# A change to a kernel

A Trainium2 kernel in raw Bass. Each change is traced through the code before it is run; then its result is given, and at the end why.

## The inputs

From the reference program:

~~~python
D_MODEL = 1024
BATCH = 1
SEQ = 256
DEPTH = 2
HEAD_DIM = 64
N_Q_HEADS = 8
N_KV_HEADS = 2
GQA_GROUP = N_Q_HEADS // N_KV_HEADS
ATTN_WIDTH = N_Q_HEADS * HEAD_DIM
KV_WIDTH = N_KV_HEADS * HEAD_DIM
QKV_COLS = ATTN_WIDTH + 2 * KV_WIDTH
CONV_WIDTH = D_MODEL - ATTN_WIDTH
IN_COLS = QKV_COLS + 3 * CONV_WIDTH
D_FF = 2752
BLOCK = 128
WINDOW = 128
N_BUCKETS = 32
MAX_DISTANCE = 128
GRID_W = 64
ROPE_THETA = 10000.0
SHORT_K = 3
HYENA_EMB = 33
HYENA_FILTER_WIDTH = 64
HYENA_MIN_DECAY = math.log(1e-2) / 0.3
HYENA_MAX_DECAY = math.log(1e-2) / 1.5
EPS = 1e-6
NEG_INF = -1e30
N_EVEN = (DEPTH + 1) // 2
N_ODD = DEPTH // 2
DEPTH_2 = 1
MEM_LEN = 256
LRU_WIDTH = 512
LRU_BLOCKS = 8
LRU_BLOCK = LRU_WIDTH // LRU_BLOCKS
CONV_WIDTH_2 = 4
LRU_C = 8.0
MLA_HEADS = 8
QK_NOPE = 64
QK_ROPE = 32
QK_HEAD = QK_NOPE + QK_ROPE
V_DIM = 64
Q_LORA = 256
KV_LORA = 128
MLA_WIDTH = MLA_HEADS * V_DIM
Q_BLOCK = 128
MIX_WIDTH = LRU_WIDTH + MLA_WIDTH
OFF_Y = LRU_WIDTH
MEM_HEADS = 4
def setup_inputs(seed=0):
    out = dict(first_inputs(seed))
    for name, value in second_inputs(seed + 1).items():
        if name != "x":
            out[name + "_2"] = value
    return out
def setup_inputs(seed=0):
    import zlib
    import numpy as np
    out = dict(_drawn_inputs(seed))
    spreads = {}
    factors = {'rel_table': 3.23,
     'norm_g': 3.282,
     'a_qk_g': 8.0,
     'a_sink': 8.0,
     'b_conv_b': 7.248,
     'c_qk_g': 8.0,
     'd_conv_b': 4.168,
     'd_f_b1': 4.389,
     'd_f_b2': 4.673,
     'd_f_b3': 3.906,
     'd_f_freq': 7.364,
     'lru_b_a_2': 64.0,
     'lru_b_i_2': 64.0,
     'q_a_norm_2': 2.679,
     'mla_q_norm_2': 3.827,
     'mla_k_norm_2': 2.885,
     'mem_attn_norm_2': 8.0,
     'mem_norm_2': 8.0,
     'mem_q_norm_2': 8.0,
     'mem_k_norm_2': 8.0,
     'ffn_conv_b_2': 64.0,
     'lru_conv_b_2': 3.65,
     'lru_out_norm_2': 4.334,
     'mla_out_norm_2': 4.944,
     'ffn_norm_2': 8.0}
    for name, (base, spread) in spreads.items():
        noise = np.random.default_rng([zlib.crc32(name.encode()), seed]).standard_normal(out[name].shape)
        drawn = base * np.exp(spread * noise) if base else spread * noise
        out[name] = __import__('jax').numpy.asarray(drawn.astype(out[name].dtype))
    for name, factor in factors.items():
        out[name] = (out[name] * factor).astype(out[name].dtype)
    return out
~~~

## The kernel

This version passes the check below. Parts that the changes do not touch are left out, as marked.

~~~python
import math
import numpy as np
import concourse.bass as bass
from concourse import mybir
ACT = mybir.ActivationFunctionType
ALU = mybir.AluOpType
AXX = mybir.AxisListType.X
F32 = mybir.dt.float32
F32R = mybir.dt.float32r
I32 = mybir.dt.int32
P = 128
S = 256
D = 1024
KD = D // P
HD = 64
# ... lines 16 to 23 stand in the diff
PADL, PADR = 3, 3
PW = S + PADL + PADR
NPROJ = 19
# ... lines 27 to 32 left out
def columns(spec):
    at, out = 0, {}
    for name, n in spec:
        out[name] = (at, n)
# ... lines 37 to 43 stand in the diff
    ("lru_norm", 4), ("mla_norm", 4), ("mem_attn_norm", 8), ("mem_norm", 8), ("memq_norm", 1),
    ("memk_norm", 1), ("ffn_norm", 8), ("fconv_w", 3 * 2 * NFF), ("fconv_b", 2 * NFF),
    ("eps", 1), ("inv", 1), ("halfpi", 1)])
CONST, N_CONST = columns([
    ("ones", P), ("ident", P), ("ind2", 8 * 16), ("ind1", 8 * 16), ("indt", 8 * P), ("swap", P), ("swap96", P), ("krsel", P),
    ("cf", 2 * S), ("sf", 2 * S), ("ci", 2 * S), ("si", 2 * S), ("cos", S), ("sin", S)])
# ... lines 50 to 65 stand in the diff
    def ffn(f):
        for c in range(NFF + 1):
            names = [("w1", f, c), ("w3", f, c)] if c < NFF else []
            names += [("w2", f, c - 1)] if c > 0 else []
            items.append((("ffn", f, c), UNIT * len(names)))
            units.extend((n, ("ffn", f, c), UNIT * k) for k, n in enumerate(names))
            if c in MODS_OF.get(f, {}):
                items.append((("mod", MODS_OF[f][c]), ITEM))
# ... lines 74 to 91 left out
ITEMS, UNITS = stream_plan()
# ... lines 93 to 106 left out
class Signals:
    def __init__(self, nc, known):
        self.nc, self.known, self.now, self.sems, self.found = nc, known, {}, {}, {}
# ... lines 110 to 113 left out
    def mark(self, family, *key, n=1):
        self.now[family] = self.now.get(family, 0) + n
        assert (family, key) not in self.found, (family, key)
        self.found[family, key] = self.now[family]
        return self.sem(family), n
    def at(self, family, *key):
# ... lines 120 to 126 stand in the diff
        return nc.alloc_sbuf_tensor(name, [P, cols], dt)
    ring = sb("ring", RING * ITEM)
    WH = sb("WH", PARTS * UNIT, F32R)
    WL = sb("WL", PARTS * UNIT, F32R)
    par, con = sb("par", N_PARAM), sb("con", N_CONST)
    def chunks(name, n, dt=F32):
        return sb(name, n * S, dt)[:, :].rearrange("p (c t) -> p c t", t=S)
# ... lines 134 to 146 stand in the diff
    hstd, hrstd = sb("hstd", S), sb("hrstd", S)
    att = sb("att", ITEM)
    pr = att[:, 0:1024].rearrange("p (a q k) -> p a q k", a=2, q=2)
    pt = att[:, 1024:2048].rearrange("p (a k q) -> p a k q", a=2, k=2)
    V = att[:, 2048:3072].rearrange("p (t n) -> p t n", t=2)
    small = sb("small", 25)
    rates = sb("rates", 48)
# ... lines 154 to 169 stand in the diff
        return par[0:rows, a:a + n]
    def cst(name, i=0, n=None, rows=P):
        a, w = CONST[name]
# ... lines 173 to 179 stand in the diff
    ones = cst("ones")
    ident = cst("ident")
    def slot(name):
        i = PLACE[name] % RING
        return ring[:, i * ITEM:i * ITEM + COLS[name]]
    def landed(name):
        if name[0] == "mod":
            k = MOD_SLOT[name[1]]
# ... lines 188 to 199 stand in the diff
        last = {}
        for u, (_, item, _) in enumerate(UNITS):
            if item == name:
                last[low_engine(u)] = (f"low_{low_engine(u)}", u)
        return list(last.values())
    def unit_used(u):
        name = UNITS[u][0]
        if name[0] in ("w1", "w3", "w2"):
            if name[0] == "w2" and name[2] == NFF - 1:
                return "ffn_out", name[1], KD - 1
# ... lines 210 to 215 left out
    def raw(u):
        _, item, col = UNITS[u]
        return slot(item)[:, col:col + UNIT]
    def part(which, u, k, m=P):
# ... lines 220 to 268 left out
    def head_sq(k, j):
        N = HEADS[k]
# ... lines 271 to 329 left out
    def att_read(a, c):
        return ("mixed" if a == "m" else "low_att"), a, c
    ROPE_ORDER = {"c": (4, 0, 5, 1, 2, 3), "mq": range(8), "mk": range(8)}
    CONV_BANK = (3, 2, 0, 3)
    with nc.Block() as block:
# ... lines 335 to 376 stand in the diff
                    sp.dma_start(memt, mem_d).then_inc(*mark("mem_in", n=16))
            for m in range(KD):
                sp.wait_ge(*at("x_added", "ffn4", m))
                sp.dma_start(out_d[:, m, :], X[:, m, :]).then_inc(*mark("out_stored", m, n=16))
            sp.wait_ge(*at("out_stored", KD - 1))
        @block.tensor
        def _(pe):
            reader = {}
            def take(b, *who):
# ... lines 386 to 408 stand in the diff
            def norm_pair(k, l):
                take(6, "stat_root", l)
# ... lines 411 to 415 left out
            def norm_sum_chunk(k, c):
                n = NORMS[k]["n"]
                pe.wait_ge(*at("squared", k, c))
                last = pe.matmul(norm_stat(k), ones, norm_sq(k, c), start=(c == 0), stop=(c == n - 1))
                if c == n - 1:
                    last.then_inc(*mark("stat_sum", k))
            def norm_follows(k):
                def between(j):
                    if j == 2:
                        take(6, "stat_root", k)
                    norm_sum_chunk(k, j - 2)
                return between
            def norm_end(k, first):
# ... lines 429 to 435 stand in the diff
                    b = bank[4 + c % 2]
                    take(4 + c % 2, *(("g32", f, c) if f < 4 else ("up_padded", c)))
                    if c == 0:
                        return first_up(b)
                    for a, u in enumerate(up_units(f, c)):
                        o = b[:, a * S:(a + 1) * S]
                        pe.wait_ge(*at("high", u))
                        for k in range(KD):
# ... lines 444 to 467 left out
                def down(c):
# ... lines 469 to 494 left out
                    for m in range(KD):
# ... lines 496 to 498 left out
                for c in range(NFF + 1):
                    if c < NFF:
# ... lines 501 to 508 stand in the diff
                        pe.matmul(bank[6][0:8, :], bst("rel_table", 32), bst("onehot", 32), start=True, stop=True)\
                            .then_inc(*mark("line_sum"))
                    if f == 2:
                        filter_step(c)
            def filter_step(c):
                if c in (2, 4, 6):
                    i = c // 2 - 1
                    take(6, "net_arg", i)
# ... lines 517 to 572 left out
            def head_sum(k):
                N = HEADS[k]
# ... lines 575 to 581 left out
            def head_spread(k):
                N = HEADS[k]
# ... lines 584 to 599 left out
            def attention(a, waits, between=lambda h: None):
                A = ATT[a]
# ... lines 602 to 611 left out
                def attend(h):
# ... lines 613 to 616 left out
                    pe.wait_ge(*at("turned", a, h))
# ... lines 618 to 623 left out
                for h in range(n):
# ... lines 625 to 633 left out
                        scores(h + 2)
                    if h > 0:
# ... lines 636 to 652 stand in the diff
                        head_spread(a)
                proj(f"win{l}", *norm_parts(("sub", l, 1)), between=between)
                if l == 0:
                    attention("a", lambda h: [("head_normed", "a", 5)])
                else:
                    for t in range(2):
                        take(4 + t, "z_copied", t)
# ... lines 660 to 704 left out
            pe.wait_ge(*landed(("mla", 0)))
# ... lines 706 to 711 left out
            pe.wait_ge(*landed(("lru", 0)))
# ... lines 713 to 764 left out
        def _(act):
            rstd_read, hstd_read = [], []
            sq_read, cursor = [], [0, 0]
            def split_to(last):
                while cursor[0] <= min(last, len(UNITS) - 1):
                    u = cursor[0]
                    act.wait_ge(*landed(UNITS[u][1]))
# ... lines 772 to 775 left out
            def load_table(func):
                act.activation(small[:, 24:25], prm("eps"), func).then_inc(*mark("table", cursor[1]))
# ... lines 778 to 783 left out
            def begin_squares(k):
                N = NORMS[k]
# ... lines 786 to 792 left out
            def root(k):
                N = NORMS[k]
# ... lines 795 to 802 left out
            def highs(k):
                N = NORMS[k]
                for c in range(N["n"]):
                    act.wait_ge(*at("scaled", k, c))
                    o = XH[:, N["at"] + c, :]
                    if N["shift"] is None:
                        ins = act.activation(o, norm_sq(k, c), ACT.Copy)
                    else:
                        ins = act.activation(o, norm_sq(k, c), ACT.Identity, bias=N["shift"][:, c:c + 1])
                    ins.then_inc(*mark("norm_high", k, c))
            def norm(k, waits):
                load_table(ACT.Sqrt)
                squares(k, waits)
                root(k)
                highs(k)
# ... lines 818 to 828 left out
            def ffn(f):
# ... lines 830 to 861 left out
            def filter_step(c):
# ... lines 863 to 866 left out
                if c in (12, 13):
# ... lines 868 to 871 left out
                    ins = act.activation(sq_f[:, a], h_dec[:, a], ACT.Square)
                    if a == 1:
                        ins.then_inc(*mark("filter_squared"))
                        sq_read.append(("knorm_sum",))
                if c == 16:
                    act.wait_ge(*at("knorm_sum"))
                    act.activation(knorm[:, 4:8], bank[6][:, 0:4], ACT.Sqrt, bias=prm("eps")).then_inc(*mark("knorm_root"))
                if 17 <= c < 21:
                    a, f = (c - 17) // 2, (c - 17) % 2
                    act.wait_ge(*at("spectrum_sum", a, f))
                    act.activation(KF[:, a, f, :], bank[6 + f], ACT.Copy).then_inc(*mark("spectrum", a, f))
# ... lines 883 to 912 left out
            def head_squares(k, waits):
                N = HEADS[k]
# ... lines 915 to 932 left out
            def attention(a, between=lambda h: None):
                A = ATT[a]
                n = len(A["heads"])
                def exps(h):
# ... lines 937 to 939 left out
                    if A["sink"]:
                        act.activation(small[:, 8 + 2 * (h % 2):10 + 2 * (h % 2)], small[:, 2 * (h % 2):2 * (h % 2) + 2],
                                       ACT.Exp, bias=prm("sink", h)).then_inc(*mark("sink_exped", a, h))
                    for t in range(2):
                        src = sc[:, h % 2, t, :] if A["sink"] else bank[4 + h % 2][:, t * S:(t + 1) * S]
                        last = act.activation(pr[:, h % 2, t, :], src, ACT.Exp, bias=small[:, 2 * (h % 2) + t:2 * (h % 2) + t + 1],
                                              scale=1.0 if A["sink"] else A["scale"],
                                              accum_out=small[:, 4 + 2 * (h % 2) + t:5 + 2 * (h % 2) + t])
# ... lines 948 to 956 left out
                for h in range(n):
# ... lines 958 to 962 left out
                    act.activation(pt[:, h % 2, :, :], bank[6 + h % 2].rearrange("p (u q) -> p u q", u=2), ACT.Copy)\
                        .then_inc(*mark("turned", a, h))
                    if h > 0:
                        leave(h - 1)
# ... lines 967 to 973 stand in the diff
                norm(("sub", l, 1), added(f"ffn{2 * l}"))
                name, a = f"win{l}", "ac"[l]
# ... lines 976 to 997 left out
            def gates(d):
                for g in range(2):
                    for c in range(4):
                        act.wait_ge(*at("lru_product", d, g, c))
                        act.activation(LRU[d]["R" if g == 0 else "I"][:, c, :], bank[c][:, 0:S], ACT.Sigmoid,
                                       bias=prm("l_ba" if g == 0 else "l_bi", 4 * d + c)).then_inc(*mark("lru_gate", d, g, c))
# ... lines 1004 to 1081 left out
        def _(pool):
            steps = [0]
            def step(ins):
                steps[0] += 1
                ins.then_inc(*mark("pool_step", steps[0]))
                pool.wait_ge(*at("pool_step", steps[0]))
            def pool_conv(o, t, src, first, taps, w, b, done):
                tap = lambda k: src[:, first + k:first + k + S]
                ins = pool.tensor_scalar(o, tap(0), w(0), b, ALU.mult, ALU.add)
                for k in range(1, taps):
                    step(ins)
                    step(pool.tensor_scalar(t, tap(k), w(k), None, ALU.mult))
                    ins = pool.tensor_tensor(o, o, t, ALU.add)
                ins.then_inc(*mark(*done))
                pool.wait_ge(*at(*done))
            for u, (name, _, _) in enumerate(UNITS):
# ... lines 1098 to 1127 left out
                        step(pool.tensor_tensor(h, h, LRU[1]["I"][:, c, :], ALU.add))
                        pool.tensor_tensor(gel[:, c, :], gel[:, c, :], h, ALU.mult).then_inc(*mark("lru_out", c))
                if name == ("w2", 2, 12):
                    pool.wait_ge(*at("filter_squared"))
                    pool.tensor_tensor(sq_f[:, 0], sq_f[:, 0], sq_f[:, 1], ALU.add).then_inc(*mark("filter_both"))
                    pool.wait_ge(*at("filter_both"))
                    pool.tensor_tensor(sq_f[:, 0, 0], sq_f[:, 0, 0], sq_f[:, 0, 1], ALU.add).then_inc(*mark("filter_power"))
        @block.vector
        def _(dve):
            steps, cursor = [0], [0]
            def link(ins):
                steps[0] += 1
                ins.then_inc(*mark("dve_step", steps[0]))
                dve.wait_ge(*at("dve_step", steps[0]))
# ... lines 1142 to 1155 left out
            def norm(k, between=None):
                norm_root(k)
                norm_parts_of(k, between)
            def norm_root(k):
                dve.wait_ge(*at("stat_root", k))
                link(dve.reciprocal(norm_rstd(k), norm_rstd(k)))
            def norm_parts_of(k, between=None):
                N = NORMS[k]
# ... lines 1164 to 1171 left out
            def norm_scale(k, chunks):
                N = NORMS[k]
# ... lines 1174 to 1177 left out
            def norm_lows(k):
                N = NORMS[k]
                for c in range(N["n"]):
                    dve.wait_ge(*at("norm_high", k, c))
                    sq, xl, xh = norm_sq(k, c), XL[:, N["at"] + c, :], XH[:, N["at"] + c, :].bitcast(F32)
                    if N["shift"] is None:
                        ins = dve.tensor_tensor(xl, sq, xh, ALU.subtract)
# ... lines 1185 to 1214 stand in the diff
                else:
                    ins = dve.scalar_tensor_tensor(X[:, m, :], src, gate[:, m:m + 1], X[:, m, :], ALU.mult, ALU.add)
                ins.then_inc(*mark("x_added", stage, m))
            def conv(o, src, first, taps, w, b, last=None):
                tap = lambda k: src[:, first + k:first + k + S]
                link(dve.tensor_scalar(o, tap(0), w(0), b, ALU.mult, ALU.add))
                for k in range(1, taps):
                    ins = dve.scalar_tensor_tensor(o, tap(k), w(k), o, ALU.mult, ALU.add)
                    if k < taps - 1 or last is None:
                        link(ins)
# ... lines 1225 to 1231 stand in the diff
                    dve.memset(small[:, 0:1], 0.0).then_inc(*mark("gu_pads"))
                for c in range(NFF):
                    if f == 4:
# ... lines 1235 to 1237 left out
                        for a in range(2):
                            col = a * NFF + c
                            conv(guc[:, c % 2, a, :], gu[:, c % 2, a, :], 0, 3, lambda k: prm("fconv_w", 2 * NFF * k + col),
# ... lines 1241 to 1251 left out
                    if c >= 2:
                        dve.wait_ge(*at("ffn_down", f, c - 2))
                    link(dve.tensor_copy(GH[:, c % 2, :], G32))
# ... lines 1255 to 1272 stand in the diff
                gate = None
                if f < 4:
                    dve.wait_ge(*at("ada_gate", f // 2, 2 * (f % 2)))
                    gate = adav[:, 3 * (f // 2) + 2 * (f % 2), 1, :]
                for m in range(KD):
                    dve.wait_ge(*at("ffn_out", f, m | 1))
                    add_x(f"ffn{f}", m, bank[m // 2][:, (m % 2) * S:(m % 2 + 1) * S], gate)
            def start_step(c):
                if c == 9:
                    dve.wait_ge(*at("line_sum"))
                    dve.wait_ge(*at("bias_in"))
                    dve.tensor_tensor(line, bank[6][0:8, :], bst("mask", 8), ALU.add).then_inc(*mark("line_ready"))
# ... lines 1285 to 1310 left out
            def filter_step(c):
# ... lines 1312 to 1319 left out
                if 8 <= c < 12:
                    a, t = (c - 8) // 2, c % 2
                    dve.wait_ge(*at("filter", a, t))
                    ins = dve.tensor_tensor(h_dec[:, a, t, :], bank[6 + t], fst("decay", 512 * t, 512), ALU.mult)
                    if a == 1 and t == 0:
                        link(ins)
                        ins = dve.memset(h_dec[0:1, 1, 0, :], 0.0)
                    ins.then_inc(*mark("decayed", a, t))
# ... lines 1328 to 1354 left out
            def split_conv(l, c):
                dve.tensor_copy(XH[:, 4 + c, :], MIX[:, 4 + c, :]).then_inc(*mark("high_conv", l, c))
                dve.wait_ge(*at("high_conv", l, c))
                dve.tensor_tensor(XL[:, 4 + c, :], MIX[:, 4 + c, :], XH[:, 4 + c, :].bitcast(F32), ALU.subtract)\
                    .then_inc(*mark("low_conv", l, c))
# ... lines 1360 to 1363 left out
            def head_scale(k):
                N = HEADS[k]
# ... lines 1366 to 1369 left out
            def rope(k):
                cos, sin, _, r = ROPES[k]
                order = ROPE_ORDER[k]
                for i, j in enumerate(order):
# ... lines 1374 to 1384 left out
                    dve.tensor_tensor(s, s, t, ALU.add).then_inc(*mark("rotated", k, j))
            def attention(a, between=lambda h: None):
                A = ATT[a]
# ... lines 1388 to 1391 left out
                def maxima(h):
                    dve.wait_ge(*at("scores", a, h))
                    if h >= 2:
                        dve.wait_ge(*at("exped", a, h - 2))
                    mx = small[:, 12 + 2 * (h % 2):14 + 2 * (h % 2)]
# ... lines 1397 to 1403 stand in the diff
                        ins = dve.tensor_scalar(neg(h), mx, prm("sink", h), -1.0, ALU.max, ALU.mult)
                    else:
                        link(dve.tensor_reduce(mx, bank[4 + h % 2].rearrange("p (q k) -> p q k", q=2), AXX, ALU.max))
                        ins = dve.tensor_scalar(neg(h), mx, -A["scale"], None, ALU.mult)
                    ins.then_inc(*mark("negmax", a, h))
                def low(c):
# ... lines 1410 to 1412 left out
                    dve.tensor_tensor(XL[:, c, :], bank[c % 4][:, 0:S], XH[:, c, :].bitcast(F32), ALU.subtract)\
                        .then_inc(*mark("low_att", a, c))
# ... lines 1415 to 1430 left out
                if per == 1:
                    low(n - 2)
# ... lines 1433 to 1447 stand in the diff
                else:
                    norm(("sub", 1, 0))
                ffn(2 * l)
                norm(("sub", l, 1))
                name = f"win{l}"
                if l == 0:
                    dve.wait_ge(*at("line_out"))
                    def gated_conv(j):
# ... lines 1456 to 1458 left out
                        link(dve.tensor_tensor(PR[:, 11 + c, body], PR[:, 11 + c, body], PR[:, j, body], ALU.mult))
                        o = MIX[:, 4 + c, :]
# ... lines 1461 to 1470 stand in the diff
                            head_scale("a")
                        if j >= 17:
# ... lines 1473 to 1482 left out
                else:
# ... lines 1484 to 1503 left out
                    def convolved(h):
                        if h < 2:
# ... lines 1506 to 1515 left out
                            dve.tensor_tensor(Y[:, 1, h, :], Y[:, 1, h, :], YT, ALU.add).then_inc(*mark("spectra_mult", h))
                        elif 3 <= h < 7:
# ... lines 1518 to 1521 left out
                            dve.scalar_tensor_tensor(X1[:, c, :], bank[CONV_BANK[c]][:, 0:S], knorm[:, c:c + 1],
                                                     X1[:, c, :], ALU.mult, ALU.add).then_inc(*mark("convolved", c))
# ... lines 1524 to 1548 left out
                link(dve.tensor_tensor(L["I"], L["I"], L["X"], ALU.mult))
# ... lines 1550 to 1559 left out
            for d in range(2):
# ... lines 1561 to 1563 left out
                dve.scalar_tensor_tensor(L["R"], L["X"], 1.0, L["R"], ALU.add, ALU.mult).then_inc(*mark("lru_var", d))
            head_scale("mk")
            rope("mk")
            def states(h):
                if 1 <= h < 5:
# ... lines 1569 to 1571 left out
                    for c in (2 * ((h - 1) % 2), 2 * ((h - 1) % 2) + 1):
# ... lines 1573 to 1575 left out
                        dve.tensor_tensor_scan(h_, a_, b_, 0.0, ALU.mult, ALU.add).then_inc(*mark("lru_state", d, c))
# ... lines 1577 to 1612 left out
def put(out, table, name, value, i=0):
    value = np.asarray(value)
    a = table[name][0] + i
    out[:value.shape[0], a:a + value.shape[1]] = value
def constants():
    con = np.zeros((P, N_CONST), np.float32)
    bi, fi = np.zeros((32, N_BIAS), np.float32), np.zeros((P, N_FILTER), np.float32)
# ... lines 1620 to 1648 left out
    rows = (np.arange(P) % 64) // 2
    put(con, CONST, "cos", np.cos(ang.astype(np.float64)).T[rows])
    put(con, CONST, "sin", np.sin(ang.astype(np.float64)).T[rows])
# ... lines 1652 to 1655 left out
    put(fi, FILTER, "z", z.T)
    deltas = np.abs(np.linspace(math.log(1e-2) / 0.3, math.log(1e-2) / 1.5, 512, dtype=np.float32))
    put(fi, FILTER, "decay", tiled(np.exp(-tt * deltas)))
# ... lines 1659 to 1668 stand in the diff
def chunked(w, k=P, m=P):
    return w.reshape(w.shape[0] // k, k, w.shape[1] // m, m).transpose(1, 2, 0, 3)
def padded(w, rows, cols):
    return np.pad(w, ((0, rows - w.shape[0]), (0, cols - w.shape[1])))
def lay_out(i):
# ... lines 1674 to 1680 stand in the diff
        for k, what in enumerate(("qg", "kg")):
            put_p(f"{n}_{what}", np.tile(f[src][0, k], 2)[:, None])
    put_p("sink", np.tile(f["a_sink"][0], (P, 1)))
# ... lines 1684 to 1694 left out
    put_p("mq_norm", f["mla_q_norm_2"].T)
    put_p("mk_norm", f["mla_k_norm_2"].T)
    put_p("eps", np.full((P, 1), EPS))
    put_p("halfpi", np.full((P, 1), math.pi / 2))
    inv = np.float32(10000.0) ** (-np.arange(0, 32, 2, dtype=np.float32) / np.float32(32))
    put_p("inv", np.concatenate([np.zeros(64, np.float32), inv, inv])[:, None])
    con, bi, fi = constants()
    put(bi, BIAS, "rel_table", f["rel_table"])
    for k in range(4):
# ... lines 1704 to 1712 stand in the diff
        c = padded(w2, F, D).reshape(NFF, P, D)
        for j in range(NFF + 1):
            rows = [a[:, j].reshape(P, -1), b[:, j].reshape(P, -1)] if j < NFF else []
            blocks["ffn", n, j] = np.concatenate(rows + ([c[j - 1]] if j else []), 1)
    def proj(name, w, per=3):
        a = chunked(w)
        for k in range(0, a.shape[1], per):
            blocks[name, k // per] = a[:, k:k + per]
# ... lines 1721 to 1743 left out
    blocks["wmv", 0], blocks["wmv", 1] = wv[:, :ITEM], wv[:, ITEM:]
    proj("wmq", f["w_mem_q_2"][0])
    proj("wmo", f["w_mem_o_2"][0], 6)
    ffn(4, f["w_up_2"][0][:, :NFF * P], f["w_up_2"][0][:, NFF * P:], f["w_down_2"][0])
    stream = np.zeros((len(ITEMS), P, ITEM), np.float32)
    for k, (name, n) in enumerate(ITEMS):
# ... lines 1750 to 1763 stand in the diff
        known = build(nc, *args, out, known)
    r = run_bass_kernel_spmd(nc, [{f"in_{n}": a for n, a in arrays.items()}], core_ids=[0])
    got = r.results[0]["out"]
    return np.ascontiguousarray(got.transpose(1, 0, 2).reshape(D, S).T)[None]
~~~

## The check

Each version is built for the chip and then run in the instruction-level simulator with its race detector on. The run must end, and the outputs must be finite and agree with the reference within bounds. A version can fail by a data race, a semaphore race, a deadlock, NaN or inf, wrong values, a read of memory that it has not written, or a refusal by the build. The simulator fills memory that was never written with NaN and refuses most reads of bytes that still belong to an earlier tile. The race detector takes semaphore waits and drains, with what follows from them, as order. Queue order serves between TensorE's matmuls and transposes, except in the row-tile case below; on another engine it does not order a compute instruction's write after an earlier compute instruction's read, whatever the distance. It also counts as data races, when nothing orders them, two engines on one PSUM bank and 32-partition quadrant, reads included; two matmuls from different row tiles of one tiling mode into one bank and quadrant; and two Pool instructions in which different Q7 cores both read or both write the same 16 partitions, the cores being counted from each operand's start partition. A wait on an engine's compute instruction covers its earlier compute instructions. Most reads of SBUF or PSUM bytes last written under another tensor's name are refused, padding included.

## Change 1, to the kernel above

~~~diff
--- before.py
+++ after.py
@@ -16,8 +16,8 @@
 NFF = 22
 UNIT = 8 * P
 ITEM = 3 * UNIT
-MOD_COLS = ITEM // KD
-MOD_ITEMS = 9 * D // MOD_COLS
+MOD_ROWS = ITEM // D
+MOD_ITEMS = 9 * D // (MOD_ROWS * P)
 RING = 3
 PARTS = 4
 HEAD_MODS = 6
@@ -37,7 +37,7 @@
         at += n
     return out, at
 PARAM, N_PARAM = columns([
-    ("c", 8), ("b_mod", 144), ("norm_g", 48), ("a_qg", 1), ("a_kg", 1), ("c_qg", 1), ("c_kg", 1),
+    ("b_mod", 144), ("norm_g", 48), ("a_qg", 1), ("a_kg", 1), ("c_qg", 1), ("c_kg", 1),
     ("sink", 8), ("bconv_w", 12), ("bconv_b", 4), ("dconv_w", 36), ("dconv_b", 12), ("skip", 4),
     ("f_b", 3), ("f_freq", 1), ("attn_norm", 8), ("lconv_w", 32), ("lconv_b", 8), ("l_ba", 8),
     ("l_bi", 8), ("l_lam", 8), ("qa_norm", 2), ("kva_norm", 1), ("mq_norm", 1), ("mk_norm", 1),
@@ -50,16 +50,25 @@
 BIAS, N_BIAS = columns([("rel_table", 8), ("onehot", 512), ("mask", 512)])
 FILTER, N_FILTER = columns([("z", S), ("w1", 64), ("w2", 64), ("w3", 64), ("w4", 1024), ("decay", 2 * 512)])
 def mod_plan():
-    slot = {i: i % 4 for i in range(20)}
+    slot = {i: i for i in range(HEAD_MODS)}
+    slot.update({i: i % 4 for i in range(HEAD_MODS, 20)})
     slot.update({20: 0, 21: 1})
-    slot.update({i: i % 4 for i in range(22, 36)})
-    slot.update({i: 2 + i % 2 for i in range(36, 48)})
-    ffns = {}
-    for f, (a, b) in enumerate([(HEAD_MODS, 20), (22, 36), (36, 48)]):
+    slot.update({i: i % 4 for i in range(22, 34)})
+    slot.update({i: 2 + i % 2 for i in range(34, 48)})
+    ffns, rows = {}, {}
+    for f, (a, b, late) in enumerate([(HEAD_MODS, 20, 1), (22, 34, 1), (34, 46, 0), (46, 48, 2)]):
         n = b - a
         ffns[f] = {(k * (NFF - 1)) // n: a + k for k in range(n)}
-    return slot, ffns, {3: 20, 6: 21}
-MOD_SLOT, MODS_OF, WIN_MODS = mod_plan()
+        for c, i in ffns[f].items():
+            for r in range(MOD_ROWS):
+                h = 2 * c + late + r
+                rows.setdefault((f, h // 2, h % 2), []).append((i, r))
+    win = {3: 20, 6: 21}
+    for j, i in win.items():
+        for r in range(MOD_ROWS):
+            rows.setdefault(("win0", j + r), []).append((i, r))
+    return slot, ffns, rows, win
+MOD_SLOT, MODS_OF, MOD_ROW_AT, WIN_MODS = mod_plan()
 def stream_plan():
     items = [(("mod", i), ITEM) for i in range(HEAD_MODS)]
     units = []
@@ -120,7 +129,7 @@
         if self.known is not None:
             return self.sem(family), self.known[family, key]
         return self.sem(family), 1
-def build(nc, stream, param_d, const_d, bias_d, filter_d, x_d, mem_d, pos_d, out_d, known):
+def build(nc, stream, param_d, const_d, bias_d, filter_d, x_d, mem_d, pos_d, c_d, out_d, known):
     sig = Signals(nc, known)
     mark, at = sig.mark, sig.at
     def sb(name, cols, dt=F32):
@@ -134,13 +143,14 @@
     X = chunks("X", KD)
     XH, XL = chunks("XH", KD, F32R), chunks("XL", KD, F32R)
     SQ = chunks("SQ", KD)
-    MIX = chunks("MIX", KD)
+    kf_mix = sb("kf_mix", 2 * 2 * 512 + KD * S)[:, :]
+    kf_flat, mix_flat = kf_mix[:, 0:2048], kf_mix[:, 2048:4096]
+    KF = kf_flat.rearrange("p (a f c) -> p a f c", a=2, f=2)
+    MIX = mix_flat.rearrange("p (c t) -> p c t", t=S)
     PR = sb("PR", NPROJ * PW)[:, :].rearrange("p (c t) -> p c t", t=PW)
     pr_flat = PR.rearrange("p c t -> p (c t)")
     scr = sb("scr", 2 * ITEM)
-    KF = sb("KF", 2 * 2 * 512)[:, :].rearrange("p (a f c) -> p a f c", a=2, f=2)
-    knorm, cond = sb("knorm", 8), sb("cond", 8)
-    acc_mod = sb("acc_mod", 2 * MOD_COLS)[:, :].rearrange("p (a n) -> p a n", a=2)
+    knorm, cond = sb("knorm", 8), sb("cond", D)
     modv = sb("modv", 144)
     adav = sb("adav", 2 * 3 * 16)[:, :].rearrange("p (i k c) -> p i k c", k=2, c=8)
     SG, GH, GL = chunks("SG", 2), chunks("GH", 2, F32R), chunks("GL", 2, F32R)
@@ -154,16 +164,15 @@
     tmp = chunks("tmp", 2)
     G32 = tmp[:, 1, :]
     mrope = chunks("mrope", 2)
-    rel_rows_d = nc.dram_tensor("rel_rows", [P, 8 * 512], F32)
+    rel_line_d = nc.dram_tensor("rel_line", [8, 512], F32)
     bank = [nc.alloc_psum_tensor(f"bank{b}", [P, 512], F32)[:, :] for b in range(8)]
-    mod_slots = [scr[:, 0:ITEM], scr[:, ITEM:2 * ITEM], pr_flat[:, 0:ITEM], att[:, :]]
+    mod_slots = [scr[:, 0:ITEM], scr[:, ITEM:2 * ITEM], pr_flat[:, 0:ITEM], att[:, :], kf_mix[:, 0:ITEM],
+                 ring[:, (RING - 1) * ITEM:RING * ITEM]]
     rel = scr[:, ITEM:2 * ITEM].rearrange("p (h m) -> p h m", m=384)
     sc = scr[:, 0:1024].rearrange("p (a q k) -> p a q k", a=2, q=2)
     MK = scr[:, 2048:3072].rearrange("p (c t) -> p c t", t=S)
-    mix_flat = MIX.rearrange("p c t -> p (c t)")
-    line = mix_flat[0:8, N_BIAS:N_BIAS + 512]
-    posi = mix_flat[:, N_BIAS + 512:N_BIAS + 512 + S].bitcast(I32)
-    kf_flat = KF.rearrange("p a f c -> p (a f c)")
+    line = kf_flat[0:8, N_BIAS:N_BIAS + 512]
+    posi = kf_flat[:, N_BIAS + 512:N_BIAS + 512 + S].bitcast(I32)
     lat = kf_flat[:, 0:3 * S].rearrange("p (c t) -> p c t", t=S)
     def prm(name, i=0, n=1, rows=P):
         a = PARAM[name][0] + i
@@ -173,7 +182,7 @@
         return con[0:rows, a + i:a + i + (w if n is None else n)]
     def bst(name, rows=P):
         a, w = BIAS[name]
-        return mix_flat[0:rows, a:a + w]
+        return kf_flat[0:rows, a:a + w]
     def fst(name, i=0, n=None, rows=P):
         a, w = FILTER[name]
         return scr[0:rows, a + i:a + i + (w if n is None else n)]
@@ -188,12 +197,6 @@
             return sig.sem(f"mod_landed{k}"), 16 * sum(MOD_SLOT[i] == k for i in range(name[1] + 1))
         i = PLACE[name]
         return sig.sem(f"slot_landed{i % RING}"), 16 * (i // RING + 1)
-    def on_pe(i):
-        return i in (0, 3)
-    def mod_bank(i):
-        return i if i < HEAD_MODS else 7
-    def mod_read(i):
-        return ("mod_summed" if on_pe(i) else "mod_acc"), i
     def item_read(name):
         if name[0] in ("lru", "mla"):
             return [("lru_product", 1, 1, 3) if name[0] == "lru" else ("v_product", 1)]
@@ -335,42 +338,45 @@
         @block.sync
         def _(sp):
             sp.dma_start(par[:, :], param_d).then_inc(*mark("par_in", n=16))
+            sp.dma_start(cond[:, :], c_d.partition_broadcast(P)).then_inc(*mark("c_in", n=16))
             sp.dma_start(con[:, 0:2 * P], const_d[:, 0:2 * P]).then_inc(*mark("ones_in", n=16))
             for name, n in ITEMS:
                 if name[0] == "mod":
                     i = name[1]
                     k = MOD_SLOT[i]
                     for p in [p for p in range(i) if MOD_SLOT[p] == k][-1:]:
-                        sp.wait_ge(*at(*mod_read(p)))
+                        sp.wait_ge(*at("mod_read", p))
                     if i == MODS_OF[1][0]:
                         sp.wait_ge(*at("low_att", "a", 3))
                         sp.wait_ge(*at("low_conv", 0, 3))
                     sp.dma_start(mod_slots[k], stream[ITEM_AT[name], :, 0:n]).then_inc(sig.sem(f"mod_landed{k}"), 16)
                 else:
                     i = PLACE[name]
+                    if i == RING - 1:
+                        sp.wait_ge(*at("mod_read", HEAD_MODS - 1))
                     if i >= RING:
                         for w in item_read(WEIGHTS[i - RING]):
                             sp.wait_ge(*at(*w))
                     sp.dma_start(slot(name), stream[ITEM_AT[name], :, 0:n])\
                         .then_inc(sig.sem(f"slot_landed{i % RING}"), 16)
-                if name == ("ffn", 0, 0):
+                if name == ("ffn", 0, 3):
                     sp.dma_start(con[:, 2 * P:N_CONST], const_d[:, 2 * P:N_CONST]).then_inc(*mark("con_in", n=16))
                 if name == ("mod", 1):
                     sp.dma_start(X, x_d).then_inc(*mark("x_in", n=16))
-                if name == ("ffn", 0, 1):
-                    sp.dma_start(mix_flat[0:32, 0:N_BIAS], bias_d).then_inc(*mark("bias_in", n=16))
+                if name == ("ffn", 0, 2):
+                    sp.wait_ge(*at("mod_read", 4))
+                    sp.dma_start(kf_flat[0:32, 0:N_BIAS], bias_d).then_inc(*mark("bias_in", n=16))
                     sp.dma_start(posi, pos_d.partition_broadcast(P)).then_inc(*mark("pos_in", n=16))
-                if name == ("ffn", 0, 12):
+                if name == ("ffn", 0, 14):
                     sp.wait_ge(*at("line_ready"))
-                    sp.dma_start(rel_rows_d.ap().rearrange("p (h m) -> h p m", h=8),
-                                 line.unsqueeze(1).to_broadcast([8, P, 512])).then_inc(*mark("line_out", n=16))
+                    sp.dma_start(rel_line_d.ap(), line).then_inc(*mark("line_out", n=16))
                 if name == ("win0", 6):
-                    sp.wait_ge(*at("mod_acc", WIN_MODS[6]))
+                    sp.wait_ge(*at("mod_read", WIN_MODS[6]))
                     sp.wait_ge(*at("line_out"))
-                    skew = bass.AP(rel_rows_d, P - 1, [[8 * 512 - 1, P], [512, 8], [1, 384]])
+                    skew = bass.AP(rel_line_d, 1, [[1, P], [512, 8], [1, 384]])
                     sp.dma_start(rel, skew).then_inc(*mark("rel_in", n=16))
                 if name == ("ffn", 2, 1):
-                    sp.wait_ge(*at("mod_acc", MODS_OF[2][0] - 1))
+                    sp.wait_ge(*at("mod_read", MODS_OF[2][0] - 1))
                     sp.dma_start(scr[:, 0:N_FILTER], filter_d).then_inc(*mark("filter_in", n=16))
                 if name == ("wout2", 2):
                     sp.wait_ge(*at("lru_out", 3))
@@ -386,23 +392,6 @@
                 if b in reader:
                     pe.wait_ge(*at(*reader[b]))
                 reader[b] = who
-            def mod_sum(i):
-                b = bank[mod_bank(i)]
-                take(mod_bank(i), "mod_added", i)
-                if on_pe(i):
-                    w = mod_slots[MOD_SLOT[i]].rearrange("p (k n) -> p k n", k=KD)
-                    pe.wait_ge(*landed(("mod", i)))
-                    pe.wait_ge(*at("cond"))
-                    for j in range(3):
-                        for k in range(KD):
-                            last = pe.matmul(b[:, j:j + 1], w[:, k, j * P:(j + 1) * P], cond[:, k:k + 1],
-                                             start=(k == 0), stop=(k == KD - 1))
-                else:
-                    pe.wait_ge(*at("mod_acc", i))
-                    for j in range(3):
-                        last = pe.matmul(b[:, j:j + 1], acc_mod[:, i % 2, j * P:(j + 1) * P], ones[:, 0:1],
-                                         start=True, stop=True)
-                last.then_inc(*mark("mod_summed", i))
             def norm(k):
                 take(6, "stat_root", k)
                 norm_sum(k)
@@ -429,7 +418,6 @@
                 for c in range(first, KD):
                     norm_sum_chunk(k, c)
             def ffn(f):
-                mods = MODS_OF.get(f, {})
                 key = ("sub", f // 2, 2 * (f % 2)) if f < 4 else "ffn2"
                 follows = (("sub", 0, 1), ("sub", 1, 0), ("sub", 1, 1), "attn2", None)[f]
                 def up(c):
@@ -501,8 +489,6 @@
                         up(c)
                     if c > 0:
                         down(c - 1)
-                    if c - 2 in mods:
-                        mod_sum(mods[c - 2])
                     if f == 0 and c == 8:
                         pe.wait_ge(*at("bias_in"))
                         take(6, "line_ready")
@@ -636,17 +622,13 @@
                         attend(h - 1)
                 attend(n - 1)
             pe.wait_ge(*at("ones_in"))
-            for i in range(HEAD_MODS):
-                mod_sum(i)
-                if i == 1:
-                    norm(("sub", 0, 0))
-            pe.wait_ge(*at("con_in"))
+            norm(("sub", 0, 0))
             for l in range(2):
                 ffn(2 * l)
                 a = "ac"[l]
                 def between(j):
-                    if l == 0 and j - 3 in WIN_MODS:
-                        mod_sum(WIN_MODS[j - 3])
+                    if l == 0 and j == 8:
+                        pe.wait_ge(*at("con_in"))
                     if j == 8:
                         head_sum(a)
                     if j == 11:
@@ -967,7 +949,8 @@
                     between(h)
                 leave(n - 1)
             act.wait_ge(*at("par_in"))
-            act.activation(cond[:, :], prm("c", 0, 8), ACT.Silu).then_inc(*mark("cond"))
+            act.wait_ge(*at("c_in"))
+            act.activation(cond[:, :], cond[:, :], ACT.Silu).then_inc(*mark("cond"))
             for l in range(2):
                 norm(("sub", l, 0), (lambda c: [("x_in",)]) if l == 0 else added("ffn1"))
                 ffn(2 * l)
@@ -1185,30 +1168,31 @@
                     else:
                         ins = dve.scalar_tensor_tensor(xl, sq, N["shift"][:, c:c + 1], xh, ALU.add, ALU.subtract)
                     ins.then_inc(*mark("norm_low", k, c))
-            def mod_add(i):
-                dve.wait_ge(*at("mod_summed", i))
-                dve.tensor_tensor(modv[:, 3 * i:3 * i + 3], bank[mod_bank(i)][:, 0:3], prm("b_mod", 3 * i, 3), ALU.add)\
-                    .then_inc(*mark("mod_added", i))
+            def mod_row(i, r):
+                w = mod_slots[MOD_SLOT[i]][:, r * D:(r + 1) * D]
+                col = MOD_ROWS * i + r
+                if r == 0:
+                    dve.wait_ge(*landed(("mod", i)))
+                ins = dve.tensor_tensor_reduce(w, w, cond[:, :], 1.0, prm("b_mod", col), ALU.mult, ALU.add,
+                                               accum_out=modv[:, col:col + 1])
+                if r == MOD_ROWS - 1:
+                    ins.then_inc(*mark("mod_read", i))
+                    mod_done(i)
+            def mod_done(i):
                 if i in in_done:
                     l, k = in_done[i]
-                    dve.wait_ge(*at("mod_added", i))
+                    dve.wait_ge(*at("mod_read", i))
                     dve.scalar_tensor_tensor(adav[:, 3 * l + k, 0, :], mod_cols(l, k, 1), 1.0,
                                              prm("norm_g", (3 * l + k) * 8, 8), ALU.add, ALU.mult)\
                         .then_inc(*mark("ada_in", l, k))
                 if i in gate_done:
                     l, k = gate_done[i]
-                    dve.wait_ge(*at("mod_added", i))
+                    dve.wait_ge(*at("mod_read", i))
                     dve.tensor_scalar(adav[:, 3 * l + k, 1, :], mod_cols(l, k, 2), 1.0 if k == 1 else 0.5, None, ALU.mult)\
                         .then_inc(*mark("ada_gate", l, k))
-            def mod_acc(i):
-                w = mod_slots[MOD_SLOT[i]].rearrange("p (k n) -> p k n", k=KD)
-                a = acc_mod[:, i % 2, :]
-                dve.wait_ge(*landed(("mod", i)))
-                link(dve.tensor_scalar(a, w[:, 0, :], cond[:, 0:1], None, ALU.mult))
-                for k in range(1, KD - 1):
-                    link(dve.scalar_tensor_tensor(a, w[:, k, :], cond[:, k:k + 1], a, ALU.mult, ALU.add))
-                dve.scalar_tensor_tensor(a, w[:, KD - 1, :], cond[:, KD - 1:KD], a, ALU.mult, ALU.add)\
-                    .then_inc(*mark("mod_acc", i))
+            def mod_rows(*where):
+                for i, r in MOD_ROW_AT.get(where, []):
+                    mod_row(i, r)
             def add_x(stage, m, src, gate):
                 if gate is None:
                     ins = dve.tensor_tensor(X[:, m, :], src, X[:, m, :], ALU.add)
@@ -1225,7 +1209,6 @@
                     else:
                         ins.then_inc(*mark(*last))
             def ffn(f):
-                mods = MODS_OF.get(f, {})
                 split_to(up_units(f, 0)[1])
                 if f == 4:
                     link(dve.memset(gu[:, :, :, :], 0.0))
@@ -1255,18 +1238,14 @@
                     dve.tensor_tensor(GL[:, c % 2, :], G32, GH[:, c % 2, :].bitcast(F32), ALU.subtract)\
                         .then_inc(*mark("gated", f, c))
                     split_to(up_units(f, c)[1] + PARTS)
-                    if c - 2 in mods:
-                        mod_add(mods[c - 2])
-                    if c in mods:
-                        mod_acc(mods[c])
+                    mod_rows(f, c, 0)
                     if f == 0:
                         start_step(c)
                     if f == 2:
                         filter_step(c)
                     if c > 0:
                         split_to(UNIT_AT["w2", f, c - 1] + PARTS)
-                if NFF - 2 in mods:
-                    mod_add(mods[NFF - 2])
+                    mod_rows(f, c, 1)
                 if f in (0, 2):
                     link(dve.memset(PR[:, :, 0:PADL], 0.0))
                     link(dve.memset(PR[:, :, PADL + S:PW], 0.0))
@@ -1397,7 +1376,7 @@
                     if A["sink"]:
                         for t in range(2):
                             ins = dve.scalar_tensor_tensor(sc[:, h % 2, t, :], bank[4 + h % 2][:, t * S:(t + 1) * S], A["scale"],
-                                                           rel[:, h, P * (1 - t):P * (1 - t) + S], ALU.mult, ALU.add)
+                                                           rel[:, h, P * t:P * t + S][:, ::-1], ALU.mult, ALU.add)
                         ins.then_inc(*mark("scored", a, h))
                         dve.wait_ge(*at("scored", a, h))
                         link(dve.tensor_reduce(mx, sc[:, h % 2], AXX, ALU.max))
@@ -1433,15 +1412,11 @@
                 low(n // per - 1)
             dve.wait_ge(*at("par_in"))
             dve.wait_ge(*at("cond"))
-            for i in (1, 2):
-                mod_acc(i)
-            for i in range(3):
-                mod_add(i)
-            norm_root(("sub", 0, 0))
-            for i in (4, 5):
-                mod_acc(i)
-            for i in (3, 4, 5):
-                mod_add(i)
+            for i in range(HEAD_MODS):
+                for r in range(MOD_ROWS):
+                    mod_row(i, r)
+                if i == 2:
+                    norm_root(("sub", 0, 0))
             for l in range(2):
                 if l == 0:
                     norm_parts_of(("sub", 0, 0))
@@ -1461,10 +1436,7 @@
                         conv(o, PR[:, 11 + c, :], PADL - 1, 3, lambda k: prm("bconv_w", 4 * k + c), prm("bconv_b", c))
                         link(dve.tensor_tensor(o, o, PR[:, 7 + c, body], ALU.mult))
                     def between(j):
-                        if j in WIN_MODS:
-                            mod_acc(WIN_MODS[j])
-                        if j - 4 in WIN_MODS:
-                            mod_add(WIN_MODS[j - 4])
+                        mod_rows("win0", j)
                         if j == 10:
                             head_inverse("a")
                         if j == 12:
@@ -1659,10 +1631,10 @@
     r = np.arange(511) - 255
     onehot = np.zeros((32, 512))
     onehot[t5_bucket(r), np.arange(511)] = 1
-    put(bi, BIAS, "onehot", onehot)
+    put(bi, BIAS, "onehot", onehot[:, ::-1])
     mask = np.full((8, 512), NEG_INF)
     mask[:, :511][:, np.abs(r) <= 128] = 0
-    put(bi, BIAS, "mask", mask)
+    put(bi, BIAS, "mask", mask[:, ::-1])
     return con, bi, fi
 def feature_cols(a):
     return a.reshape(-1, P).T
@@ -1674,7 +1646,6 @@
     f = {k: np.asarray(v) for k, v in i.items()}
     par = np.zeros((P, N_PARAM), np.float32)
     put_p = lambda name, v, at=0: put(par, PARAM, name, v, at)
-    put_p("c", feature_cols(f["c"]))
     put_p("b_mod", feature_cols(f["b_mod"]))
     put_p("norm_g", feature_cols(f["norm_g"]))
     for n, src in (("a", "a_qk_g"), ("c", "c_qk_g")):
@@ -1704,9 +1675,9 @@
         put(fi, FILTER, f"w{k + 1}", f[f"d_f_w{k + 1}"][0])
     blocks = {}
     for l in range(2):
-        m = f["w_mod"][l].reshape(KD, P, MOD_ITEMS, MOD_COLS).transpose(1, 2, 0, 3)
+        m = f["w_mod"][l].T.reshape(MOD_ITEMS, MOD_ROWS, P, D).transpose(0, 2, 1, 3)
         for k in range(MOD_ITEMS):
-            blocks["mod", MOD_ITEMS * l + k] = m[:, k]
+            blocks["mod", MOD_ITEMS * l + k] = m[k]
     def ffn(n, w1, w3, w2):
         F = NFF * P
         a, b = chunked(padded(w1, D, F)), chunked(padded(w3, D, F))
@@ -1750,14 +1721,14 @@
         stream[k, :, :n] = blocks[name].reshape(P, n)
     turned = lambda a: np.ascontiguousarray(a[0].T.reshape(KD, P, S).transpose(1, 0, 2))
     return {"stream": stream, "params": par, "consts": con, "bias": bi, "filter": fi, "x": turned(f["x"]),
-            "mem": turned(f["mem_2"]), "positions": f["positions_2"]}
+            "mem": turned(f["mem_2"]), "positions": f["positions_2"], "c": f["c"]}
 def kernel(**inputs):
     import concourse.bacc as bacc
     from concourse.bass_utils import run_bass_kernel_spmd
     arrays = lay_out(inputs)
     known = None
     for _ in range(2):
-        nc = bacc.Bacc("TRN2", target_bir_lowering=False, num_devices=1)
+        nc = bacc.Bacc("TRN2", target_bir_lowering=False, num_devices=1, dynamic_dma_scratch_size=4096)
         args = [nc.dram_tensor(f"in_{n}", a.shape, mybir.dt.from_np(a.dtype), kind="ExternalInput").ap()
                 for n, a in arrays.items()]
         out = nc.dram_tensor("out", (P, KD, S), F32, kind="ExternalOutput").ap()
~~~

### Trace

1. The hunks, in order.
- `MOD_ROWS = 3`; `MOD_ITEMS` stays 24. `c` leaves `par`.
- `mod_plan`: slots for 48 items, four ffn ranges (6–19, 22–33, 34–45, 46–47), a row table, win mods 20 and 21.
- `build` takes `c_d`. `KF` and `MIX` become views of `kf_mix`; `cond` grows to 1024 columns; `acc_mod` goes.
- `rel_line` [8, 512] replaces the replicated DRAM rows. Mod slots 4 (`kf_mix`) and 5 (last ring slot) are added; bias, line and positions move to `kf_flat`.
- Sync: `c_in`, waits on `mod_read`, later `con_in` and line DMA, new skew.
- TensorE: `mod_sum` removed; `con_in` wait moves to win0 j = 8.
- ScalarE: SiLU in place on `cond`.
- VectorE: `mod_row` with `tensor_tensor_reduce`; rows at half steps; reversed `rel` read.
- Host: reversed onehot and mask, transposed `w_mod`, extra input `c`, smaller DMA scratch.

2. Layout of the products. Item k row r holds, at partition p, output feature (3k + r)·128 + p against all 1024 inputs. `modv` column is 3i + r, matching `b_mod` in `feature_cols` order. `cond` holds all 1024 inputs on every partition. The reduction adds `b_mod` as its starting scalar. For i = 47, r = 2 the column is 143, the last. Values agree. All operands are in SBUF and start at partition 0, so the VectorE quadrant rule is kept.

3. Is `cond` ready? VectorE waits `cond`, which ScalarE marks after waiting `c_in` and `par_in`. The in-place SiLU is one instruction. The rank of `c` and the handling of it by `partition_broadcast` lie outside the printed lines; nothing there shows a mismatch.

4. The head. Items 0–5 take slots 0–5. Slot 4 covers `kf_mix[:, 0:3072]`, and the bias DMA waits `mod_read` 4 before writing `kf_flat`. Slot 5 is ring slot 2; place 2 waits `mod_read` 5. Both aliases keep one tensor name each. Neither wait is circular: VectorE reads 0–5 with no need of ring data, and `norm_root` needs `x_in`, which is issued after mod 1. Closed.

5. Row table. f = 0, item 6, c = 0, late 1: h = 1, 2, 3, that is (0,1), (1,0), (1,1). Item 7, c = 1: h = 3, 4, 5. Item 12, c = 9: h = 19, 20, 21. Item 19, c = 19: h = 39, 40, 41, ending at (20,1). f = 2, item 45, c = 19: h = 38–40. f = 3: item 46 at h = 2–4, item 47 (c = 10) at h = 22–24. Every h is below 44, so every row runs. Win0: 20 at j 3–5, 21 at j 6–8. No item is dropped.

6. Does the last row's accumulator reach its reader? `mod_read` rides on row 2, and `mod_done` waits it before reading `modv`; a wait on an engine's compute instruction covers its earlier compute instructions. Items 46 and 47 cover columns 138–143, all in the last gate, needed only at the end of ffn3. `ada_in` for sub (1,2) ends at column 135, in item 45. Consistent.

7. Does VectorE's pad memset of `PR` race with item 18's in-place row? That item ends at (19,1), and c = 20 has `link(dve.tensor_copy(GH...))`, whose wait covers it. In f = 2 item 44 (c = 17) ends at h = 36, c = 18. Closed.

8. Relative line. Old: `rel[p,m] = line[127 - p + m]`, read at m = 128(1 - t) + k, giving line[255 - 128t - p + k]. New: the reversed line at 1 + p + m is line[510 - p - m]; the reversed slice has m = 128t + 255 - k, giving the same index. The largest read is 1 + 127 + 383 = 511, inside a row. A DMA source may overlap. The line DMA at ffn 0,14 waits `line_ready`, made at c = 9; no cycle.

9. Space. `cond` adds 4064 bytes, `acc_mod` returns 3072, `par` returns 32, and the smaller scratch requests less. Growth is small.

10. Removed TensorE work. Banks 0–5 and 7 lose their mod readers along with the writers, both through `take`. `con` columns past 2P are first needed on TensorE by `head_sum` at j = 8, which follows the new wait.

11. Slot reuse against the mixers. Item 22 goes to slot 2, `pr_flat[:, 0:3072]`. Sync guards it with `if i == MODS_OF[1][0]:`, waiting `low_att a 3` and `low_conv 0 3`. Item 34, also slot 2, comes after the stream of ffn1 and waits `mod_read` 30; layer 0's mixer is then done.

12. Item 46 has slot 2 + 0 = 2, so `PR` again, chunks 0–11 (3072 / 262). It is now in f = 3, streamed directly after `("ffn", 3, 0)`. Between f = 2 and f = 3 stands layer 1's mixer, whose projections live in `PR`. What does its DMA wait for? The previous user of slot 2 is 44: `sp.wait_ge(*at("mod_read", 44))`, true since c = 18 of ffn2. The second guard names only i = 22. No wait on layer 1's attention or convolution exists. Before the change ffn3 had no mod items, so no such guard was owed.

13. Does the queue in front of it supply the order? `("ffn", 3, 0)` waits `item_read(WEIGHTS[i - 3])`. With eight output columns at three per item, `wout1` has three items, so this is `wout1` 0. Its laying-out line is left out. `item_read` returns the `low_` marks, meaning the raw block has been split, not multiplied. With `PARTS = 4`, the last unit of that item takes the place of a unit of `win1` near its end, free as soon as TensorE has used that unit, before attention. Printed calls such as `split_to(UNIT_AT["w2", f, c - 1] + PARTS)` run four units ahead across phase ends. The split calls around `win1` and attention are left out, so the exact moment is not shown; no printed line ties the split to the end of the mixer.

14. Who still reads `PR` then? In layer 0 the printed mixer reads `PR[:, 11 + c]`, `PR[:, 7 + c]` and `PR[:, j]`. Layer 1's readers are mostly left out, but its projections are in the same buffer. Here nothing but sync's waits, with what follows from them, orders item 46's DMA after the engines' reads of `PR`. Item 46 can therefore overwrite projections while they are read.

15. Item 47, slot 3, at c = 10 waits through ffn 3,7's ring reads, by which time ffn3 is running on normed data, so `att` is done. Closed.

16. Weighing. Layout, rows, skew, aliases and space close. What remains is the DMA of item 46 into `PR`, with a stale `mod_read` 44 as its only explicit wait and a ring wait that can be met before layer 1's mixer ends. The forecast is a data race on `PR`, short of certain because the split calls there are unprinted.

Verdict before the run: it fails with a data race (chance of passing: 42 in 100).

### Result

The version failed with a data race.

~~~text
RaceCondition: Single-core race (core 0)
WRITE(PR) without proper synchronization with prior op READ(PR) which is PE instruction #6084, but this WRITE is only synchronized with PE instructions through #6052. The current op is SDMA packets on HWDGE queue of SP (qSPDynamicHW) engines 0,1,2,3,4,5,6,7,8,9,10,11,12,13,14,15 (#146 on engine 0).
Prior Instruction I-7617 :  PE Matmult out=[dt.float32@bank4_set+256:[[512, 128], [1, 256]]] in=[dt.float32@PR_set+1051:[[4978, 64], [1, 256]], dt.float32@PR_set+393:[[4978, 64], [1, 128]]] start_tensor_calc=True stop_tensor_calc=True tile_size=(64, 128) tile_position=(0, 0)  update:S[scores]++1
Current Instruction I-407 :  SP DMACopy wait:S[mod_read]>=45 out=[dt.float32@PR_set:[[4978, 128], [1, 3072]]] in=[dt.float32@in_stream_set+53477376:[[3072, 128], [1, 3072]]] queue=qSPDynamicHW mode=Copy oob_is_err=True cce_op=AluOpType.bypass single_packet=False ant_dge_precooked=True  update:S[mod_landed2]+=16
~~~

## Trying a fix

Steps 12 to 14 found this: `mod_read` >= 45 is the mark of item 44, and the write covers `PR` columns 0 to 3071. PE #6084 reads chunks 4 (1051) and 1 (393) for `scores`; the DMA is ordered only through #6052. Item 46 needs layer 1's mixer guard.

~~~diff
--- before.py
+++ after.py
@@ -347,7 +347,8 @@
                     for p in [p for p in range(i) if MOD_SLOT[p] == k][-1:]:
                         sp.wait_ge(*at("mod_read", p))
-                    if i == MODS_OF[1][0]:
-                        sp.wait_ge(*at("low_att", "a", 3))
-                        sp.wait_ge(*at("low_conv", 0, 3))
+                    for l in range(2):
+                        if i == MODS_OF[2 * l + 1][0]:
+                            sp.wait_ge(*at("low_att", "ac"[l], 3))
+                            sp.wait_ge(*at("low_conv", l, 3))
                     sp.dma_start(mod_slots[k], stream[ITEM_AT[name], :, 0:n]).then_inc(sig.sem(f"mod_landed{k}"), 16)
                 else:
~~~

`MODS_OF[3][0]` is 46, so its DMA now waits for layer 1's last attention and convolution splits, as item 22 does for layer 0. All of `wout1` and `("ffn", 3, 0)` precede the waits in the queue, and nothing before those marks should need a later item, so a deadlock is unlikely. The remaining risks are that layer 1's marks, whose calls are left out, differ in order, or that a second fault was hidden. Both look small. Chance of passing: 84 in 100.

The patched version passed the check.

The run confirms that two waits before item 46 are enough for the check; it does not show that both are needed. The patched version was not run on a chip. It cures the fault and keeps every part of the change, but item 46, and whatever sync issues after it, can no longer start before layer 1's last attention and convolution splits. The forecast's stream order for `wout1` and its layer 1 marks rested on left-out lines.

## Why change 1 failed

The rule comes from the check: semaphore waits and drains, with what follows from them, order a DMA's write after an engine's read. A wait for the slot's previous streamed item does not cover uses of the buffer that come after that item's mark.

In the passing kernel the guard for `MODS_OF[1][0]` alone sufficed because items 36–47 streamed in ffn2, so no mod item wrote `PR` after layer 1's projections. On a chip mod weights could replace queries and keys before they are read (not run).

The trace in hindsight. Steps 12 and 13 decided it, and they hold: the wait for `mod_read` 44 is met in ffn2, and the ring wait for `wout1` 0 need not outlast the mixer.

Step 13 rested on left-out lines, the split calls around `win1` and attention and the laying out of `wout1`. The first result settles it: the order that the queue had supplied stopped short of a `scores` matmul. Step 14 could not name layer 1's readers; that matmul is one of them.

The patched version, which differs only in the guard, settles for the check the doubts of steps 3 and 9, the `partition_broadcast` of `c` and space.

To carry over. When a streamed item that borrows another buffer moves to a later phase, check that its DMA is ordered, by its own waits or through others, after that buffer's readers in the phases it now follows; the wait for the slot's previous streamed item does not cover readers that come after its mark.
